# A change to a kernel

A Trainium2 kernel in Tile. Each change is traced through the code before it is run; then its result is given, and at the end why.

## The inputs

From the reference program:

~~~python
D_MODEL = 1024
BATCH = 1
SEQ = 512
DEPTH = 2
DEC_BATCH = 8
DEC_SEQ = 4
PAST_LEN = 2048
PAGE_SIZE = 128
HEAD_DIM = 64
N_MIXERS = 2
N_A_LAYERS = (DEPTH + 1) // 2
N_B_LAYERS = DEPTH // 2
WINDOWS = (128, 512, 2048)
DILATIONS = (1, 4, 16)
N_GROUPS = 3
GROUP_HEADS = 4
A_HEADS = N_GROUPS * GROUP_HEADS
A_KEYS = WINDOWS[0] // DILATIONS[0] + 1
A_QKV = 3 * A_HEADS * HEAD_DIM
A_OUT = GROUP_HEADS * HEAD_DIM
Q_BLOCK = 128
N_MEM = 256
MEM_HEADS = 4
MEM_W = MEM_HEADS * HEAD_DIM
RWKV_W = 3 * D_MODEL // 4
RWKV_HEADS = RWKV_W // HEAD_DIM
LORA_DECAY = 64
LORA_A = 64
C_SHIFT = 3 * RWKV_W + LORA_DECAY + LORA_A
GN_EPS = 64e-5
A_GATE = A_OUT + MEM_W
A_IN = A_QKV + MEM_W + A_GATE
B_GATE = RWKV_W + MEM_W
B_IN = C_SHIFT + MEM_W + B_GATE
N_BUCKETS = 32
MAX_DISTANCE = WINDOWS[-1]
RMS_EPS = 1e-6
NEG_INF = -1e30
SCALE = HEAD_DIM ** -0.5
kernel_name = "hybrid_dilated_rwkv7_memory_decoder_step"
~~~

The reference program's inputs, by name, type and shape:

~~~text
x_prompt: float32 [1, 512, 1024]
x_sample: float32 [8, 4, 1024]
mem_prompt: float32 [1, 256, 1024]
cache_mem_kv: float32 [2, 8, 256, 2, 4, 64]
cache_win0: float32 [1, 8, 128, 2, 4, 64]
cache_win1: float32 [1, 8, 512, 2, 4, 64]
cache_win2: float32 [1, 8, 2048, 2, 4, 64]
state_wkv: float32 [1, 8, 12, 64, 64]
state_shift: float32 [1, 8, 2432]
norm_pre: float32 [2, 1024]
norm_post: float32 [2, 1024]
norm_mem: float32 [2, 1024]
w_mem_kv: float32 [2, 1024, 512]
rel_bias: float32 [32, 12]
w_in_a: float32 [1, 1024, 3072]
w_out_a: float32 [1, 512, 1024]
w_in_b: float32 [1, 1024, 3712]
w_out_b: float32 [1, 1024, 1024]
rwkv_mu: float32 [1, 2432]
rwkv_w0: float32 [1, 768]
rwkv_w_up: float32 [1, 64, 768]
rwkv_a0: float32 [1, 768]
rwkv_a_up: float32 [1, 64, 768]
rwkv_k_k: float32 [1, 768]
rwkv_k_a: float32 [1, 768]
rwkv_r_k: float32 [1, 12, 64]
rwkv_ln_w: float32 [1, 768]
rwkv_ln_b: float32 [1, 768]
~~~

## The kernel

This version passes the check below. Parts that the changes do not touch are left out, as marked.

~~~python
import math
from contextlib import ExitStack
import numpy as np
import concourse.bass as bass
import concourse.bacc as bacc
import concourse.tile as tile
from concourse import mybir
import concourse.bass_utils as bass_utils
F32 = mybir.dt.float32
F32R = mybir.dt.float32r
AF = mybir.ActivationFunctionType
ALU = mybir.AluOpType
# ... lines 13 to 28 stand in the diff
HF = 272
HALF = (slice(0, HF), slice(HF, NT))
SCALE = 0.125
NEG = -1e30
N_BUCKETS, MAX_DISTANCE = 32, 2048
GORD = (1, 2, 0)
def _bucket(dist):
    dist = np.asarray(dist)
    exact = N_BUCKETS // 2
    d = np.maximum(dist, 1).astype(np.float32)
    large = exact + (np.log(d / np.float32(exact)) / np.float32(math.log(MAX_DISTANCE / exact))
                     * np.float32(N_BUCKETS - exact)).astype(np.int32)
    return np.where(dist < exact, dist, np.minimum(large, N_BUCKETS - 1))
def _constants():
    c = {}
    c["ident"] = np.eye(128, dtype=np.float32)
    c["flip"] = np.ascontiguousarray(np.eye(128, dtype=np.float32)[::-1])
    ohp = np.zeros((33, 9, 256), np.float32)
    for m in range(9):
        for x in range(255):
# ... lines 49 to 51 left out
            elif m == 7:
# ... lines 53 to 62 left out
    for t in range(4):
        for j, dil in enumerate((4, 16)):
# ... lines 65 to 74 left out
        for j, g in enumerate(GORD):
            for t2 in range(4):
                ok = t2 <= t if g == 0 else t2 == t
                for b in range(8):
                    col = 1152 + j * 32 + t2 * 8 + b
                    if ok:
                        ohs[_bucket((1, 4, 16)[g] * (t - t2)), t, col] = 1.0
                    bad[:, t, col] = 1.0
                    if ok:
                        bad[b, t, col] = 0.0
# ... lines 85 to 103 left out
    st, tt = np.arange(64)[:, None], np.arange(64)[None, :]
    c["mk"] = np.tile(np.concatenate([st < tt, st <= tt], 1).astype(np.float32), (2, 1))
    st, tt = np.arange(32)[:, None], np.arange(32)[None, :]
    mk = np.concatenate([st < tt, st <= tt], 1).astype(np.float32)
    same = np.tile(st // 4 == tt // 4, (1, 2))
    c["mks"] = np.tile(mk * same, (4, 1))
# ... lines 110 to 120 left out
PV = {}
# ... lines 122 to 124 left out
    PV[_name] = slice(_n, _n + _w)
    _n += _w
NPV = _n
class Ctx:
    pass
def _device(tc, I, O):
    nc = tc.nc
    es = ExitStack()
    def pool(stack, name, bufs=1, space=None, side=None):
# ... lines 134 to 146 left out
    def ps_t(name):
        return psum[0].tile([128, 512], F32, tag="t", bufs=2, name=name)
    def ps_q(name):
        return psum[0].tile([128, 512], F32, tag="q" if p1s else "t", bufs=1 if p1s else 2, name=name)
# ... lines 151 to 154 left out
    def ps_c(tag, name, bufs=1):
        return psum[0].tile([128, 512], F32, tag=tag, bufs=bufs, name=name)
    p0 = ExitStack()
    psum[0] = pool(p0, "ps0", 1, PSUM)
    ident = pc.tile([128, 128], F32, name="ident")
    pv = pc.tile([128, NPV], F32, name="pv")
# ... lines 161 to 163 left out
    mhalf = pc.tile([128, 1], F32, name="mhalf")
    nc.vector.memset(ones, 1.0)
    nc.vector.memset(mhalf, -0.5)
    def vec(name, j):
        s = PV[name]
        return pv[:, s.start + j:s.start + j + 1]
    def split_piece(src, name, hl=None, lo_eng=nc.gpsimd):
        raw = pw.tile([128, 512], F32, tag="raw", bufs=RAWB, name=f"raw_{name}")
        nc.sync.dma_start(raw, src)
        if hl is None:
            hi = pw.tile([128, 512], F32R, tag="hi", bufs=HB, name=f"hi_{name}")
            lo = pw.tile([128, 512], F32R, tag="lo", bufs=HB, name=f"lo_{name}")
        else:
            hi, lo = hl
# ... lines 178 to 180 left out
    def split_w(src, name, hl=None):
# ... lines 182 to 186 left out
    def mm3(ps, w, k0, xh, xl, nk, n):
        for kt in range(nk):
            hi, lo = w[(k0 + kt) // 4]
# ... lines 190 to 196 left out
    def rstd_of(acc, n, bank, name, out=None):
        nb = (n + 127) // 128
        rv = pn.tile([128, 2, 3], F32, tag="rv", name=f"rv_{name}")
# ... lines 200 to 206 left out
        rvx = pn.tile([128, 3, 128], F32, tag="rvx", bufs=1, name=f"rvx_{name}")
        nc.scalar.copy(rvx[:, 0:nb], rv[:, 1, 0:nb, None].to_broadcast([128, nb, 128]))
        ps = bank(f"rs_{name}")
# ... lines 210 to 220 left out
    def memory_in(l, pm, hl=None):
# ... lines 222 to 224 left out
        sq = []
# ... lines 226 to 243 left out
    def memory_kv(l, mh, ml, pm, kvpool):
        kT[l] = kvpool.tile([128, 2, 256], F32, name=f"mkT{l}")
        vM[l] = kvpool.tile([128, 2, 256], F32, name=f"mvM{l}")
        for mt in range(4):
# ... lines 248 to 250 left out
            if mt < 2:
                dst = kT[l][:, mt, :]
            else:
                dst = pm.tile([128, 256], F32, tag="mvT", bufs=2, name=f"mvT{l}{mt}")
# ... lines 255 to 271 left out
    kn = pl.tile([128, 3, 2, 32], F32, name="kn")
# ... lines 273 to 279 left out
        ps = [ps_mm(f"{name}h{h}") for h in range(2)]
        for i, (hi, lo) in enumerate(w):
# ... lines 282 to 289 left out
    with ExitStack() as pro:
        pm = pool(pro, "x", 1)
        for h in range(2):
            x = [pm.tile([128, 4, HF], F32, name=f"x{h}{i}") for i in range(2)]
            sq = []
            for i in range(2):
# ... lines 296 to 303 left out
                sq.append(pm.tile([128, 4, HF], F32, tag="sq", bufs=2, name=f"sq{h}{i}"))
# ... lines 305 to 347 left out
        pt = ps_t(f"vt{g}{f}")
# ... lines 349 to 353 left out
        pt = ps_t(f"vn{g}{f}")
# ... lines 355 to 357 left out
    def cross(l, qm, o, o0, pcache, pool):
        for f in range(2):
            for qb in range(4):
                n = f"x{l}{f}{qb}"
                if l:
                    S = [ps_t(f"S{n}{hh}") for hh in range(2)]
                else:
                    S = ps_s(f"S{n}")
                    S = [S[:, 0:512], S[:, 512:1024]]
# ... lines 367 to 370 left out
                P = pool.tile([128, 2, 256], F32, tag="xP", name=f"P{n}")
# ... lines 372 to 400 left out
        for bg in range(2):
            n = f"y{l}{bg}"
            S = (ps_t if l else ps_s)(f"S{n}")
# ... lines 404 to 413 left out
            P = pool.tile([128, 2, 256], F32, tag="xP", name=f"P{n}")[:, 0]
# ... lines 415 to 459 left out
    with ExitStack() as pro:
# ... lines 461 to 466 left out
        bv = pm.tile([4, 9 * 256], F32, name="bv")
# ... lines 468 to 510 left out
    def attention(f, pat):
        q, k = [qkv[0, g, f] for g in range(3)], [qkv[1, g, f] for g in range(3)]
        for c in range(4):
            po = ps_o(f"o{f}{c}")
            for hh in range(2):
# ... lines 516 to 518 left out
                S = ps_s(f"S{n}")
# ... lines 520 to 522 left out
                P = pat.tile([128, 768], F32, tag="P", bufs=2, name=f"P{n}")
# ... lines 524 to 534 left out
                for j in range(6):
                    dst = pa4[:, j * 128:j * 128 + 128] if j < 4 else pa2[:, j * 128 - 512:j * 128 - 384]
# ... lines 537 to 546 left out
    pss = ExitStack()
    pst = pool(pss, "st", 1, side="right")
    sP = [pst.tile([128, 1248], F32, name=f"sP{bg}") for bg in range(2)]
    def sample_keys(bg):
        for j in range(2):
            kc = [cc(f"kc{bg}{j}{b4}").rearrange("p (f r) -> p f r", f=2) for b4 in range(4)]
# ... lines 553 to 563 left out
        pt = ps_c("so", f"sA{bg}2")
# ... lines 565 to 569 left out
    def sample_softmax(bg):
        P = sP[bg]
        pt = ps_c("so", f"sC{bg}")
# ... lines 573 to 580 left out
        nc.scalar.activation(P, P, AF.Exp, bias=m1[:, 0:1], scale=1.0, accum_out=m1[:, 1:2])
# ... lines 582 to 584 left out
    def sample_turn(bg):
        P = sP[bg]
# ... lines 587 to 592 left out
        pt = ps_c("so", f"spn{bg}")
# ... lines 594 to 618 left out
        pt = ps_c("so", f"osel{bg}")
# ... lines 620 to 648 left out
        def evac(h, ps, j=j):
# ... lines 650 to 659 left out
    def squares(acc, src, mt, name):
        sq = po_.tile([128, HF], F32, tag="sqo", bufs=4, name=f"sqo{name}")
# ... lines 662 to 666 left out
    def product(h, mt):
# ... lines 668 to 670 left out
        hi, lo = wo[mt]
        ps = ps_mm(f"o0{mt}{h}")
# ... lines 673 to 676 left out
        nc.vector.tensor_scalar(z[h][:, mt], ps[:, :HF], vec("post0", mt), None, ALU.mult)
        return late
    def post(h, kt):
        xr = po_.tile([128, HF], F32, tag="xr", bufs=3, name=f"xr0{h}{kt}")
        nc.sync.dma_start(xr, I["x"][h][:, kt])
        nc.vector.tensor_tensor(z[h][:, kt], z[h][:, kt], rp[h], ALU.mult)
        (nc.vector if kt % 8 in RADD else nc.gpsimd).tensor_tensor(z[h][:, kt], z[h][:, kt], xr, ALU.add)
        nc.scalar.activation(xg[h][0][:, kt], z[h][:, kt], AF.Copy, scale=vec("pre1", kt))
        nc.vector.scalar_tensor_tensor(xg[h][1][:, kt], z[h][:, kt], vec("pre1", kt),
                                       xg[h][0][:, kt].bitcast(F32), ALU.mult, ALU.subtract)
# ... lines 687 to 698 left out
    rp[0] = rstd_of(acc[0], HF, ps_q, "p00")
# ... lines 700 to 712 left out
    rp[1] = rstd_of(acc[1], HF, ps_q, "p01")
# ... lines 714 to 719 left out
    late = [lambda h=h, acc=acc[h]: rstd_of(acc, HF, ps_q, f"x1{h}", rs[1][h]) for h in range(2)]
    pos.close()
    pbs.close()
    p0.close()
    p1 = ExitStack()
    otag[0] = "y"
    p1s.append(1)
    psum[0] = pool(p1, "ps1", 1, PSUM)
    rw = pool(p1, "rw", 1)
    mk = rw.tile([128, 128], F32, name="mk")
    mks = rw.tile([128, 64], F32, name="mks")
    smask = rw.tile([128, 8], F32, name="smask")
    bd1 = rw.tile([128, 128], F32, name="bd1")
    ind2 = rw.tile([128, 2], F32, name="ind2")
    hv = rw.tile([128, 4, 6], F32, name="hv")
    shout = rw.tile([128, 19, 9], F32, name="shout")
    for t, n in ((mk, "mk"), (mks, "mks"), (smask, "smask"), (bd1, "bd1"), (ind2, "ind2")):
        nc.sync.dma_start(t, I[n])
    nc.vector.tensor_scalar(hv[:, 0], pv[:, PV["w0"]], 0.5, None, ALU.mult)
# ... lines 739 to 744 stand in the diff
    pp = pool(pr, "prep", 1)
    sh0 = pp.tile([128, 19, 8], F32, name="sh0")
    scanm = pp.tile([128, NT], F32, name="scanm")
    lora = pp.tile([128, NT], F32, name="lora")
# ... lines 749 to 755 stand in the diff
        nc.gpsimd.memset(C[:, 0:1], 0.0)
        nc.gpsimd.tensor_copy(S[:, :, 0], sh0[:, m])
        def evac(h, ps):
            if late:
                late.pop(0)()
            if h == 0:
                nc.vector.tensor_tensor(C[:, 1:273], ps[:, :HF], rs[1][0], ALU.mult)
            else:
                nc.vector.tensor_tensor(C[:, 273:513], ps[:, :240], rs[1][1][:, 0:240], ALU.mult)
                nc.vector.tensor_tensor(S[:, :, 1:5], ps[:, 240:272].rearrange("p (b t) -> p b t", t=4),
                                        rs[1][1][:, 240:272].rearrange("p (b t) -> p b t", t=4), ALU.mult)
# ... lines 767 to 778 stand in the diff
        def evac(h, ps):
            s = uj[:, HALF[h]]
            if j >= 8:
                nc.vector.tensor_tensor(s, ps[:, :HF], rs[1][h], ALU.mult)
                return
            gt = pn.tile([128, HF], F32, tag="gt", name=f"gt1{j}{h}")
            nc.vector.scalar_tensor_tensor(s, ps[:, :HF], 0.5, rs[1][h], ALU.mult, ALU.mult)
            nc.scalar.activation(gt, s, AF.Tanh)
            nc.vector.scalar_tensor_tensor(s, gt, 1.0, s, ALU.add, ALU.mult)
# ... lines 788 to 924 stand in the diff
        Q0, Q1 = [slice(64 * hh, 64 * hh + 32) for hh in range(2)], [slice(64 * hh + 32, 64 * hh + 64) for hh in range(2)]
        d1 = pdr.tile([2, 32, 34, 32], F32, tag="d1", bufs=2, name=f"d1{g}")
        d2 = pdr.tile([2, 34, 32, 32], F32, tag="d2", bufs=2, name=f"d2{g}")
        TT = rw.tile([68, 32, 32], F32, tag="TT", bufs=1, name=f"TT{g}")
        N_ = SA[:, 0].rearrange("p j (c b t) -> p (j c) b t", b=2, t=32)
        for hh in range(2):
            for b, Q in enumerate((Q0, Q1)):
                nc.sync.dma_start(d1[hh][:, 16 * b:16 * b + 16], N_[Q[hh], :, b])
            nc.sync.dma_start(d1[hh][:, 32:34], SAs[Q0[hh]])
        for hh in range(2):
            nc.sync.dma_start(TT[34 * hh:34 * hh + 34], d1[hh].rearrange("s u t -> u s t"))
        nc.vector.memset(TT.rearrange("p s t -> p (s t)")[:, 0:1024:33], 1.0)
        for s in range(1, 31):
            w = 31 - s
            pd = rw.tile([68, 256], F32, tag="pd", bufs=1, name=f"pd{g}{s}")
            pd = pd[:, 0:s * w].rearrange("p (j t) -> p j t", t=w)
            nc.vector.tensor_tensor(pd, TT[:, s:s + 1, s + 1:32].to_broadcast([68, s, w]),
                                    TT[:, 0:s, s:s + 1].to_broadcast([68, s, w]), ALU.mult)
            nc.vector.tensor_tensor(TT[:, 0:s, s + 1:32], TT[:, 0:s, s + 1:32], pd, ALU.add)
        nc.sync.dma_start(d2.rearrange("h u j t -> (h u) j t"), TT)
        for hh in range(2):
            for b, Q in enumerate((Q0, Q1)):
                nc.sync.dma_start(N_[Q[hh], :, b], d2[hh, 16 * b:16 * b + 16].rearrange("u j t -> j u t"))
            nc.sync.dma_start(SAs[Q0[hh]], d2[hh, 32:34].rearrange("u j t -> j u t"))
        X = rw.tile([128, 16, 32], F32, tag="zx", bufs=2, name=f"X{g}")
        both = (nc.vector.tensor_copy, nc.scalar.copy)
        for step in range(3):
            pt = ps_q(f"X{g}{step}")
            for u in range(16):
                for hh in range(2):
                    cs = slice(32 * u, 32 * u + 32)
                    a, b = Q0[hh], Q1[hh]
                    if step == 0:
                        nc.tensor.matmul(pt[a, cs], N_[a, u, 0], ident[a, a], start=True, stop=True)
                    elif step == 1:
                        nc.tensor.matmul(pt[b, cs], N_[a, u, 1], X[a, u], start=True, stop=True)
                    else:
                        nc.tensor.matmul(pt[a, cs], X[b, u], N_[b, u, 1], start=True, stop=True)
            for hh in range(2):
# ... lines 964 to 976 stand in the diff
                for hh, r in enumerate(H2):
                    o_ = r if wide else Q0[hh]
                    w = 32 if wide else 64
                    nc.tensor.matmul(pt[o_, w * j:w * j + w], lhs[rows[hh], j], rhs[rows[hh], j], start=True, stop=True)
            if wide:
                nc.vector.tensor_copy(dst, pt[:, 0:64].rearrange("p (j t) -> p j t", j=2))
# ... lines 983 to 991 stand in the diff
        def norm(yps, n, name, out):
            st = rw.tile([128, 4, 8], F32, tag="gst", bufs=2, name=f"gst{g}{name}")
            y = rw.tile([128, 8, 64], F32, tag="yc", bufs=1, name=f"yc{g}{name}")[:, 0:n]
            y2 = rw.tile([128, 8, 64], F32, tag="zx", bufs=2, name=f"y2{g}{name}")[:, 0:n]
            yps = yps[:, 0:n * 64].rearrange("p (c v) -> p c v", v=64)
            nc.vector.tensor_reduce(st[:, 0, 0:n], yps, AX.X, ALU.add)
            nc.vector.scalar_tensor_tensor(y, st[:, 0, 0:n, None].to_broadcast([128, n, 64]), -1.0 / 64, yps,
                                           ALU.mult, ALU.add)
            nc.scalar.activation(y2, y, AF.Square)
            nc.vector.tensor_reduce(st[:, 1, 0:n], y2, AX.X, ALU.add)
            nc.vector.tensor_scalar(st[:, 2, 0:n], st[:, 1, 0:n], 1.0 / 64, 64e-5, ALU.mult, ALU.add)
            nc.gpsimd.tensor_tensor(st[:, 3, 0:n], st[:, 2, 0:n], mhalf.to_broadcast([128, n]), ALU.pow)
            nc.vector.tensor_tensor(y, y, st[:, 3, 0:n, None].to_broadcast([128, n, 64]), ALU.mult)
            pt = ps_q(f"gn{g}{name}")
            for c in range(n):
                for r in H2:
                    nc.tensor.matmul(pt[r, c * 64:c * 64 + 64], y[r, c, :], ident[r, r], start=True, stop=True)
            out(pt)
        def add_affine(p, src, cols, shape):
            o_ = bvs[p][:, cols]
# ... lines 1012 to 1017 stand in the diff
            S0 = rw.tile([128, 8, 64], F32, tag="S0", bufs=1, name=f"S0{n}")
            nc.sync.dma_start(S0, I["wkv"][p])
            pz = ps_q(f"z{n}")
            for x, Q in enumerate((Q0, Q1)):
                for hh, r in enumerate(H2):
                    nc.tensor.matmul(pz[Q[hh], :], AR[r, j, x, SM], S0[r].rearrange("p b v -> p (b v)"), start=True, stop=True)
            zt = rw.tile([128, 8, 64], F32, tag="zx", bufs=2, name=f"zt{n}")
            nc.vector.tensor_tensor(zt, pz.rearrange("p (b v) -> p b v", b=8),
                                    smask[:, :, None].to_broadcast([128, 8, 64]), ALU.mult)
            zr = rw.tile([128, 64], F32, tag="zr", bufs=2, name=f"zr{n}")
            zrs[j] = zr
            nc.vector.tensor_reduce(zr, zt.rearrange("p b v -> p v b"), AX.X, ALU.add)
            nc.gpsimd.tensor_tensor(S0, S0, DT[:, j, 8:16, None].to_broadcast([128, 8, 64]), ALU.mult)
            for hh in range(2):
                r0 = Q0[hh]
                nc.vector.tensor_tensor(UVs[r0, j], UVs[r0, j], zr[r0], ALU.add)
            UX = rw.tile([128, 8, 64], F32, tag="zx", bufs=2, name=f"UX{n}")
            nc.gpsimd.tensor_tensor(UX, UVs[:, j, None, :].to_broadcast([128, 8, 64]),
                                    smask[:, :, None].to_broadcast([128, 8, 64]), ALU.mult)
            pst = ps_q(f"st{n}")
            for r in H2:
                nc.tensor.matmul(pst[r, :], BKs[r, j], UX[r].rearrange("p b v -> p (b v)"), start=True, stop=True)
            nc.vector.tensor_tensor(S0, pst.rearrange("p (b v) -> p b v", b=8), S0, ALU.add)
            nc.sync.dma_start(O["wkv_s"][p], S0)
        def sample_y():
            yps = ps_q(f"ys{g}")
            for k in range(2):
                for q in QO:
                    hh, j = q // 2, q % 2
                    r, r1, rq = H2[hh], Q1[hh], slice(32 * q, 32 * q + 32)
                    if k == 0:
                        nc.tensor.matmul(yps[rq, 0:64], SRs[r, j], UVs[r, j], start=True, stop=False)
                    else:
                        nc.tensor.matmul(yps[rq, 0:64], ident[r1, r1], zrs[j][r1], start=False, stop=True)
            def out(pt):
# ... lines 1053 to 1058 stand in the diff
        def y_of(c, St):
            nonlocal yps
            a, b = [ab for ab in YB[g] if ab[0] <= c < ab[1]][0]
            if c == a:
                yps = ps_c("y", f"y{g}_{c}")
            for j in range(2):
                cs = slice(((c - a) * 2 + j) * 64, ((c - a) * 2 + j) * 64 + 64)
                for k in range(0 if c else 1, 3):
                    for r in H2:
                        lhs = AR[r, j, 1, CH[c]] if k == 0 else SR[r, 2 - k, j, CH[c]]
                        rhs = St[r, j] if k == 0 else UV[r, 2 - k, j, CH[c]]
                        nc.tensor.matmul(yps[r, cs], lhs, rhs, start=k == (0 if c else 1), stop=k == 2)
            if c == b - 1:
                def out(pt):
                    pt = pt[:, 0:(b - a) * 128].rearrange("p (c j t) -> p c j t", j=2, t=64)
                    for j in range(2):
                        add_affine(2 * g + j, pt[:, :, j], slice(64 * a, 64 * b), True)
                norm(yps, 2 * (b - a), f"{a}", out)
        for c in range(8):
            n = f"{g}_{c}"
            pz, pst = (t[:, (c % 4) * 128:(c % 4) * 128 + 128] for t in (zt, stt))
            for j in range(2):
                for r in H2:
                    nc.tensor.matmul(pst[r, 64 * j:64 * j + 64], BK[r, j, 1, CH[c]], UV[r, 1, j, CH[c]],
                                     start=j == 0, stop=False)
            if c:
                for j in range(2):
                    for r in H2:
                        nc.tensor.matmul(pz[r, 64 * j:64 * j + 64], AR[r, j, 0, CH[c]], St[r, j], start=True, stop=True)
                u = UV[:, 0, :, CH[c]]
                nc.vector.tensor_tensor(u, pz.rearrange("p (j v) -> p j v", j=2), u, ALU.add)
                Sd = rw.tile([128, 2, 64], F32, tag="Sd", bufs=2, name=f"Sd{n}")
                nc.gpsimd.tensor_tensor(Sd, St, DT[:, :, c:c + 1].to_broadcast([128, 2, 64]), ALU.mult)
            for j in range(2):
                for r in H2:
                    nc.tensor.matmul(pst[r, 64 * j:64 * j + 64], BK[r, j, 0, CH[c]], UV[r, 0, j, CH[c]],
                                     start=False, stop=j == 1)
            Sn = rw.tile([128, 2, 64], F32, tag="St", bufs=4, name=f"St{n}")
            sn = pst.rearrange("p (j v) -> p j v", j=2)
            if c:
                nc.vector.tensor_tensor(Sn, sn, Sd, ALU.add)
# ... lines 1100 to 1128 stand in the diff
    om1 = pxx.tile([128, 2, NT], F32, name="om1")
    kT[1] = pxx.tile([128, 2, 256], F32, name="mkT1r")
    vM[1] = pxx.tile([128, 2, 256], F32, name="mvM1r")
    nc.sync.dma_start(kT[1], mkd[0])
    nc.sync.dma_start(vM[1], mkd[1])
    nc.sync.dma_start(qm1, ud[8:10].rearrange("j p n -> p j n"))
    cross(1, qm1, om1, 0, pxx, pxx)
    h1 = xg_tiles("h1")
    def gated(j, hs=(0, 1)):
        if 0 in hs:
            us[j] = rw.tile([128, NT], F32, tag="u", bufs=2, name=f"ug{j}")
            nc.sync.dma_start(us[j], ud[j])
        for h in hs:
            uj = us[j][:, HALF[h]]
            if j >= 6:
                nc.vector.tensor_tensor(uj, uj, om1[:, j - 6, HALF[h]], ALU.mult)
            elif j >= 2:
                nc.vector.scalar_tensor_tensor(uj, bvs[j][:, HALF[h]], vec("lnb", j), uj, ALU.add, ALU.mult)
            nc.scalar.copy(h1[h][0][:, j], uj)
            nc.gpsimd.tensor_tensor(h1[h][1][:, j], uj, h1[h][0][:, j].bitcast(F32), ALU.subtract)
# ... lines 1149 to 1151 left out
    z = [rw.tile([128, 8, HF], F32, tag=t, bufs=2, name=f"z1{t}") for t in ("AR", "BK")]
    w2h = rw.tile([128, 4, 512], F32R, tag="UV", bufs=2, name="w2h")
    w2l = rw.tile([128, 4, 512], F32R, tag="SR", bufs=2, name="w2l")
    for m in range(4):
        split_piece(I["w_out_b"][8 + m], f"o1c{m}", (w2h[:, m], w2l[:, m]))
        wb = split_piece(I["w_out_b"][12 + m], f"o1b{m}")
        for i in range(2):
            mt = 2 * m + i
            wa = split_piece(I["w_out_b"][mt], f"o1a{mt}")
            for h in range(2):
                ps = ps_mm(f"o1{mt}{h}")
                for k, kt in enumerate((0, 1, 2, 3, 6, 7)):
                    hi, lo = wa if k < 4 else wb
                    a = k * 128 if k < 4 else (2 * i + k - 4) * 128
                    mm1(ps, hi[:, a:a + 128], lo[:, a:a + 128], h1[h][0][:, kt, :], h1[h][1][:, kt, :], HF, k == 0, k == 5)
                (nc.scalar.copy if h else nc.vector.tensor_copy)(z[h][:, mt], ps[:, :HF])
    xrs = [rw.tile([128, 8, HF], F32, tag=t, bufs=2, name=f"xr1{t}") for t in ("AR", "BK")]
    for h in range(2):
# ... lines 1170 to 1172 left out
        acc = ps_c("z" if h else "st", f"ssz1{h}")
        late = []
        for mt in range(8):
# ... lines 1176 to 1180 left out
            nc.vector.tensor_tensor(z[h][:, mt], z[h][:, mt], ps[:, :HF], ALU.add)
            sq = pxx.tile([128, HF], F32, tag="sqo", bufs=3, name=f"sqo1{mt}{h}")
            nc.scalar.activation(sq, z[h][:, mt], AF.Square)
            late.append((sq, mt))
            if mt:
                sq, m = late.pop(0)
                add_squares(acc, sq, HF, m == 0, False)
        add_squares(acc, late[0][0], HF, False, True)
        rp = rstd_of(acc, HF, ps_t, f"p1{h}")
        for kt in range(8):
            nc.vector.scalar_tensor_tensor(z[h][:, kt], z[h][:, kt], vec("post1", kt), rp, ALU.mult, ALU.mult)
# ... lines 1192 to 1197 left out
_OUT = {
# ... lines 1199 to 1207 left out
def _wtiles(w):
    K, M = w.shape
    return w.reshape(K // 128, 128, M // 128, 128).transpose(2, 1, 0, 3).reshape(M // 128, 128, K)
def kernel(**inputs):
    a = {k: np.asarray(v) for k, v in inputs.items()}
    I = dict(_CONST)
# ... lines 1214 to 1254 left out
    G = {n: np.asarray(r[f"out_{n}"]) for n in _OUT}
    global DBG
    DBG = G
    mk = G["memkv"].reshape(2, 512, 256).transpose(0, 2, 1).reshape(2, 1, 256, 2, 4, 64)
# ... lines 1259 to 1268 left out
~~~

## The check

Each version is built for the chip and then run in the instruction-level simulator with its race detector on. The run must end, and the outputs must be finite and agree with the reference within bounds. A version can fail by a data race, a semaphore race, a deadlock, NaN or inf, wrong values, a read of memory that it has not written, or a refusal by the build. The simulator fills memory that was never written with NaN and refuses most reads of bytes that still belong to an earlier tile. Tile gives a tile its slot at its first write; tiles of one tag take their slots in the order in which the code first writes them, while other ready work may be reordered; a deadlock over slots is found when the kernel is built.

## Change 1, to the kernel above

~~~diff
--- before.py
+++ after.py
@@ -13,16 +13,17 @@
 AX = mybir.AxisListType
 PSUM = bass.MemoryType.PSUM
 DRAM = bass.MemoryType.DRAM
-TMPB = 7
+TMPB = 8
 RAWB = 2
 PD = 2
 RADD = (0, 3, 6)
-GORDER = (8, 9, 0, 1, 2, 3, 6, 7, 4, 5)
-FILL = (1, 1, 0, 0)
+GORDER = (0, 1, 8, 9, 2, 3, 6, 7, 4, 5)
+COLB = 5
+PLAN = """D0 K0 R0 V0 D1 K1 S0 R1 V1 S1 C0 D2 K2 R2 V2 C0 C0 P0 C0 C0 P0 C0 C0 P0 C0 C0 C0 D3 K3 S2 R3 V3 S3 C1
+D4 K4 R4 V4 C1 C1 P1 C1 C1 P1 C1 C1 P1 C1 C1 C1 D5 K5 S4 R5 V5 S5 C2 C2 C2 P2 C2 C2 P2 C2 C2 P2 C2 C2 C2"""
 HB = 2
 KB = 4
 CCB = 5
-SAMP = (1, 2, 4)
 YB = (((0, 4), (4, 8)),) * 2 + (((0, 4), (4, 6), (6, 8)),)
 QO = (0, 2, 1, 3)
 NT = 544
@@ -739,6 +740,8 @@
     nc.vector.tensor_scalar(hv[:, 1], pv[:, PV["a0"]], 0.5, None, ALU.mult)
     nc.vector.tensor_scalar(hv[:, 2], pv[:, PV["ka"]], 0.5, None, ALU.mult)
     nc.vector.tensor_scalar(hv[:, 3], pv[:, PV["ka"]], -0.5, 1.0, ALU.mult, ALU.add)
+    mu1 = rw.tile([128, 19], F32, name="mu1")
+    nc.vector.tensor_scalar(mu1, pv[:, PV["mu"]], -1.0, 1.0, ALU.mult, ALU.add)
     CD = -0.5 * math.exp(-0.5)
     bvs = []
     pr = ExitStack()
@@ -749,7 +752,9 @@
     for t, n in ((sh0, "sh0"), (scanm, "scanm")):
         nc.sync.dma_start(t, I[n])
     def tmp(name):
-        return pp.tile([128, 553], F32, tag="tmp", bufs=TMPB, name=name)
+        return pp.tile([128, NT], F32, tag="tmp", bufs=TMPB, name=name)
+    def col(name):
+        return pp.tile([128, NT], F32, tag="col", bufs=COLB, name=name)
     def column(m, out):
         C = pp.tile([128, 553], F32, tag="C", bufs=2, name=f"C{m}")
         S = C[:, 513:553].rearrange("p (b t) -> p b t", t=5)
@@ -767,12 +772,11 @@
         proj(I["w_in_b"][m], f"b{m}", evac)
         nc.gpsimd.tensor_copy(shout[:, m, 0:1], C[:, 512:513])
         nc.gpsimd.tensor_copy(shout[:, m, 1:9], S[:, :, 4])
-        d = tmp(f"d{m}")
-        nc.gpsimd.tensor_tensor(d[:, 0:552], C[:, 0:552], C[:, 1:553], ALU.subtract)
-        nc.vector.scalar_tensor_tensor(out[:, 0:512], d[:, 0:512], vec("mu", m), C[:, 1:513], ALU.mult, ALU.add)
-        nc.vector.scalar_tensor_tensor(out[:, 512:544].rearrange("p (b t) -> p b t", t=4),
-                                       d[:, 513:553].rearrange("p (b t) -> p b t", t=5)[:, :, 0:4], vec("mu", m),
-                                       S[:, :, 1:5], ALU.mult, ALU.add)
+        so = out[:, 512:544].rearrange("p (b t) -> p b t", t=4)
+        nc.scalar.activation(out[:, 0:512], C[:, 1:513], AF.Copy, scale=mu1[:, m:m + 1])
+        nc.scalar.activation(so, S[:, :, 1:5], AF.Copy, scale=mu1[:, m:m + 1])
+        nc.vector.scalar_tensor_tensor(out[:, 0:512], C[:, 0:512], vec("mu", m), out[:, 0:512], ALU.mult, ALU.add)
+        nc.vector.scalar_tensor_tensor(so, S[:, :, 0:4], vec("mu", m), so, ALU.mult, ALU.add)
     ud = pdr.tile([10, 128, NT], F32, name="ud")
     def gate(j):
         uj = rw.tile([128, NT], F32, tag="u", bufs=2, name=f"u1{j}")
@@ -788,137 +792,150 @@
         proj(I["w_in_b"][21 + j if j < 8 else 11 + j], f"b1{j}_", evac)
         nc.sync.dma_start(ud[j], uj)
     left = list(GORDER)
-    def fill(n):
-        for _ in range(n):
-            if left:
-                gate(left.pop(0))
     column(18, lora)
-    fill(FILL[-1])
     nc.scalar.activation(lora[0:64], lora[0:64], AF.Tanh)
     H2 = (slice(0, 64), slice(64, 128))
     CH = [slice(64 * c, 64 * c + 64) for c in range(8)]
     SM = slice(512, NT)
-    def prep(g, st):
-        st.AR = rw.tile([128, 2, 2, NT], F32, tag="AR", bufs=2, name=f"AR{g}")
-        st.BK = rw.tile([128, 2, 2, NT], F32, tag="BK", bufs=2, name=f"BK{g}")
-        st.SA = rw.tile([128, 2, 2, 512], F32, tag="SA", bufs=1, name=f"SA{g}")
-        st.SR = rw.tile([128, 2, 2, 512], F32, tag="SR", bufs=2, name=f"SR{g}")
-        st.UV = rw.tile([128, 2, 2, 512], F32, tag="UV", bufs=2, name=f"UV{g}")
-        st.BKs = rw.tile([128, 2, 64], F32, tag="BKs", bufs=2, name=f"BKs{g}")
-        st.UVs = rw.tile([128, 2, 64], F32, tag="UVs", bufs=2, name=f"UVs{g}")
-        st.SAs = rw.tile([128, 2, 32], F32, tag="SAs", bufs=2, name=f"SAs{g}")
-        st.SRs = rw.tile([128, 2, 32], F32, tag="SRs", bufs=2, name=f"SRs{g}")
-        st.DT = rw.tile([128, 2, 16], F32, tag="DT", bufs=2, name=f"DT{g}")
-        AR, BK, SA, SR, UV, DT = st.AR, st.BK, st.SA, st.SR, st.UV, st.DT
-        for j in range(2):
-            p = 2 * g + j
-            n = f"{p}"
-            A_, R_ = AR[:, j, 0], AR[:, j, 1]
-            B_, K_ = BK[:, j, 0], BK[:, j, 1]
-            tw, ta = tmp(f"tw{n}")[:, :NT], tmp(f"ta{n}")[:, :NT]
-            wl = pp.tile([128, 128], F32, tag="wl", bufs=2, name=f"wl{n}")
-            nc.sync.dma_start(wl, I["wl"][p])
-            for k, (dst, hb) in enumerate(((tw, 0), (ta, 1))):
-                r = slice(64 * k, 64 * k + 64)
-                for h in range(2):
-                    ps = ps_t(f"lo{n}{k}{h}")
-                    nc.tensor.matmul(ps[:, :HF], wl[r, :], lora[r, HALF[h]], start=True, stop=True)
-                    nc.scalar.activation(dst[:, HALF[h]], ps[:, :HF], AF.Tanh, bias=hv[:, hb, p:p + 1], scale=0.5)
-            L, Lx = tmp(f"L{n}")[:, :NT], tmp(f"Lx{n}")[:, :NT]
-            nc.vector.tensor_scalar(tw, tw, CD, CD, ALU.mult, ALU.add)
-            nc.vector.tensor_tensor_scan(L, scanm, tw, 0.0, ALU.mult, ALU.add)
-            nc.gpsimd.tensor_tensor(Lx, L, tw, ALU.subtract)
-            nc.scalar.activation(R_, L, AF.Exp)
-            nc.scalar.activation(A_, Lx, AF.Exp)
-            nc.scalar.activation(B_, L, AF.Exp, scale=-1.0)
-            nc.gpsimd.tensor_copy(DT[:, j, 0:8], R_[:, 63:512:64])
-            nc.gpsimd.tensor_copy(DT[:, j, 8:16], R_[:, 515:NT:4])
-            xk = tmp(f"xk{n}")[:, :NT]
-            column(6 + p, xk)
-            fill(FILL[g])
-            kk, sq, kf = tmp(f"kk{n}")[:, :NT], tmp(f"sq{n}")[:, :NT], tmp(f"kf{n}")[:, :NT]
-            nc.scalar.activation(kk, xk, AF.Copy, scale=vec("kk", p))
-            nc.scalar.activation(sq, xk, AF.Square, scale=vec("kk", p))
-            pss = ps_t(f"kn{n}")
-            for t in range(5):
-                w = 128 if t < 4 else 32
-                nc.tensor.matmul(pss[0:w, 2 * t:2 * t + 2], sq[:, t * 128:t * 128 + w], ind2, start=True, stop=True)
-            rv = pp.tile([128, 2, 10], F32, tag="rv", bufs=2, name=f"rv{n}")
-            nc.vector.memset(rv[:, 0, 8:10], 1.0)
-            nc.vector.tensor_scalar(rv[:, 0, 0:8], pss[:, 0:8], 1e-24, None, ALU.max)
-            nc.vector.tensor_scalar(rv[0:32, 0, 8:10], pss[0:32, 8:10], 1e-24, None, ALU.max)
-            nc.gpsimd.tensor_tensor(rv[:, 1], rv[:, 0], mhalf.to_broadcast([128, 10]), ALU.pow)
-            rvx = pp.tile([128, 10, 64], F32, tag="rvx", bufs=1, name=f"rvx{n}")
-            nc.scalar.copy(rvx, rv[:, 1, :, None].to_broadcast([128, 10, 64]))
-            rvx = rvx.rearrange("p t f -> p (t f)")
-            pb1, pb2 = ps_t(f"kb{n}"), ps_t(f"kc{n}")
-            for t in range(5):
-                w = 128 if t < 4 else 32
-                dst = pb1[:, t * 128:t * 128 + 128] if t < 4 else pb2[:, 0:32]
-                nc.tensor.matmul(dst, rvx[0:w, t * 128:t * 128 + 128], ident[0:w, 0:w],
-                                 start=True, stop=True)
-            nc.vector.tensor_scalar(kf, ta, hv[:, 2, p:p + 1], hv[:, 3, p:p + 1], ALU.mult, ALU.add)
-            nc.gpsimd.tensor_tensor(kf, xk, kf, ALU.mult)
-            nc.vector.tensor_tensor(kk[:, 0:512], kk[:, 0:512], pb1, ALU.mult)
-            nc.vector.tensor_tensor(kk[:, 512:544], kk[:, 512:544], pb2[:, 0:32], ALU.mult)
-            nc.vector.scalar_tensor_tensor(ta, ta, 1.0, kk, ALU.add, ALU.mult)
-            nc.vector.tensor_tensor(K_, kf, B_, ALU.mult)
-            nc.vector.scalar_tensor_tensor(B_, ta, 0.5, B_, ALU.mult, ALU.mult)
-            nc.vector.scalar_tensor_tensor(A_, kk, -1.0, A_, ALU.mult, ALU.mult)
-            xr = tmp(f"xr{n}")[:, :NT]
-            column(p, xr)
-            fill(FILL[g])
-            nc.vector.tensor_tensor(R_, xr, R_, ALU.mult)
-            nc.vector.scalar_tensor_tensor(xr, xr, vec("rk", p), kf, ALU.mult, ALU.mult)
-            xv = tmp(f"xv{n}")[:, :NT]
-            column(12 + p, xv)
-            fill(FILL[g])
-            bv = rw.tile([128, NT], F32, tag="bv", bufs=4, name=f"bv{n}")
-            bvs.append(bv)
+    sts, qs = [Ctx() for _ in range(3)], [Ctx() for _ in range(6)]
+    def decay(p):
+        g, j, n, st, q = p // 2, p % 2, f"{p}", sts[p // 2], qs[p]
+        if j == 0:
+            st.AR = rw.tile([128, 2, 2, NT], F32, tag="AR", bufs=2, name=f"AR{g}")
+            st.BK = rw.tile([128, 2, 2, NT], F32, tag="BK", bufs=2, name=f"BK{g}")
+            st.DT = rw.tile([128, 2, 16], F32, tag="DT", bufs=2, name=f"DT{g}")
+        AR, BK, DT = st.AR, st.BK, st.DT
+        A_, R_ = AR[:, j, 0], AR[:, j, 1]
+        B_, K_ = BK[:, j, 0], BK[:, j, 1]
+        tw, ta, L, Lx = (tmp(f"{x}{n}") for x in ("tw", "ta", "L", "Lx"))
+        q.tw, q.ta, q.L, q.Lx = tw, ta, L, Lx
+        wl = pp.tile([128, 128], F32, tag="wl", bufs=2, name=f"wl{n}")
+        nc.sync.dma_start(wl, I["wl"][p])
+        for k, (dst, hb) in enumerate(((tw, 0), (ta, 1))):
+            r = slice(64 * k, 64 * k + 64)
             for h in range(2):
-                ps = ps_t(f"bo{n}{h}")
-                nc.tensor.matmul(ps[:, :HF], bd1, xr[:, HALF[h]], start=True, stop=True)
-                nc.vector.tensor_tensor(bv[:, HALF[h]], ps[:, :HF], xv[:, HALF[h]], ALU.mult)
-            def by_token(src0, src1, dst, dsts, name):
-                for x, src in enumerate((src0, src1)):
-                    pt = ps_t(f"{name}{n}{x}")
-                    for cs in CH:
-                        for r in H2:
-                            nc.tensor.matmul(pt[r, cs], src[r, cs], ident[r, r], start=True, stop=True)
-                    nc.scalar.copy(dst(x), pt)
-                pt = ps_t(f"{name}{n}s")
-                for x, src in enumerate((src0, src1)):
-                    for hh, r in enumerate(H2):
-                        q = 64 * hh + 32 * x
-                        nc.tensor.matmul(pt[q:q + 32, 0:64], src[r, SM], ident[r, r], start=True, stop=True)
-                nc.scalar.copy(dsts, pt[:, 0:64])
-            by_token(A_, xv, lambda x: UV[:, x, j], st.UVs[:, j], "av")
-            for c in range(0, 8, 2):
-                pt = ps_t(f"sc{n}{c}")
-                for i in range(2):
-                    for x in range(2):
-                        for r in H2:
-                            a = (2 * i + x) * 128
-                            nc.tensor.matmul(pt[r, a:a + 128], BK[r, j, x, CH[c + i]], AR[r, j, :, CH[c + i]],
-                                             start=True, stop=True)
-                pt = pt.rearrange("p (c x k t) -> p x c k t", x=2, k=2, t=64)
-                for dst, k in ((SA, 0), (SR, 1)):
-                    nc.vector.tensor_tensor(dst[:, :, j, 64 * c:64 * c + 128].rearrange("p x (c t) -> p x c t", c=2),
-                                            pt[:, :, :, k], mk[:, None, None, 64 * k:64 * k + 64].to_broadcast([128, 2, 2, 64]),
-                                            ALU.mult)
-            pt = ps_t(f"sc{n}s")
-            for x in range(2):
+                ps = ps_t(f"lo{n}{k}{h}")
+                nc.tensor.matmul(ps[:, :HF], wl[r, :], lora[r, HALF[h]], start=True, stop=True)
+                nc.scalar.activation(dst[:, HALF[h]], ps[:, :HF], AF.Tanh, bias=hv[:, hb, p:p + 1], scale=0.5)
+        nc.vector.tensor_scalar(tw, tw, CD, CD, ALU.mult, ALU.add)
+        nc.vector.tensor_tensor_scan(L, scanm, tw, 0.0, ALU.mult, ALU.add)
+        nc.gpsimd.tensor_tensor(Lx, L, tw, ALU.subtract)
+        nc.scalar.activation(R_, L, AF.Exp)
+        nc.scalar.activation(A_, Lx, AF.Exp)
+        nc.scalar.activation(B_, L, AF.Exp, scale=-1.0)
+        nc.gpsimd.tensor_copy(DT[:, j, 0:8], R_[:, 63:512:64])
+        nc.gpsimd.tensor_copy(DT[:, j, 8:16], R_[:, 515:NT:4])
+    def keys(p):
+        g, j, n, st, q = p // 2, p % 2, f"{p}", sts[p // 2], qs[p]
+        AR, BK, DT = st.AR, st.BK, st.DT
+        A_, R_ = AR[:, j, 0], AR[:, j, 1]
+        B_, K_ = BK[:, j, 0], BK[:, j, 1]
+        xk = q.xk = col(f"xk{n}")
+        column(6 + p, xk)
+        kk, sq, kf, ta = q.tw, q.L, q.Lx, q.ta
+        nc.scalar.activation(kk, xk, AF.Copy, scale=vec("kk", p))
+        nc.scalar.activation(sq, xk, AF.Square, scale=vec("kk", p))
+        pss = ps_t(f"kn{n}")
+        for t in range(5):
+            w = 128 if t < 4 else 32
+            nc.tensor.matmul(pss[0:w, 2 * t:2 * t + 2], sq[:, t * 128:t * 128 + w], ind2, start=True, stop=True)
+        rv = pp.tile([128, 2, 10], F32, tag="rv", bufs=2, name=f"rv{n}")
+        nc.vector.memset(rv[:, 0, 8:10], 1.0)
+        nc.vector.tensor_scalar(rv[:, 0, 0:8], pss[:, 0:8], 1e-24, None, ALU.max)
+        nc.vector.tensor_scalar(rv[0:32, 0, 8:10], pss[0:32, 8:10], 1e-24, None, ALU.max)
+        nc.gpsimd.tensor_tensor(rv[:, 1], rv[:, 0], mhalf.to_broadcast([128, 10]), ALU.pow)
+        rvx = pp.tile([128, 10, 64], F32, tag="rvx", bufs=1, name=f"rvx{n}")
+        nc.scalar.copy(rvx, rv[:, 1, :, None].to_broadcast([128, 10, 64]))
+        rvx = rvx.rearrange("p t f -> p (t f)")
+        pb1, pb2 = ps_t(f"kb{n}"), ps_t(f"kc{n}")
+        for t in range(5):
+            w = 128 if t < 4 else 32
+            dst = pb1[:, t * 128:t * 128 + 128] if t < 4 else pb2[:, 0:32]
+            nc.tensor.matmul(dst, rvx[0:w, t * 128:t * 128 + 128], ident[0:w, 0:w],
+                             start=True, stop=True)
+        nc.vector.tensor_scalar(kf, ta, hv[:, 2, p:p + 1], hv[:, 3, p:p + 1], ALU.mult, ALU.add)
+        nc.gpsimd.tensor_tensor(kf, xk, kf, ALU.mult)
+        nc.vector.tensor_tensor(kk[:, 0:512], kk[:, 0:512], pb1, ALU.mult)
+        nc.vector.tensor_tensor(kk[:, 512:544], kk[:, 512:544], pb2[:, 0:32], ALU.mult)
+        nc.vector.scalar_tensor_tensor(ta, ta, 1.0, kk, ALU.add, ALU.mult)
+        nc.vector.tensor_tensor(K_, kf, B_, ALU.mult)
+        nc.vector.scalar_tensor_tensor(B_, ta, 0.5, B_, ALU.mult, ALU.mult)
+        nc.vector.scalar_tensor_tensor(A_, kk, -1.0, A_, ALU.mult, ALU.mult)
+    def receptance(p):
+        g, j, n, st, q = p // 2, p % 2, f"{p}", sts[p // 2], qs[p]
+        AR, BK, DT = st.AR, st.BK, st.DT
+        A_, R_ = AR[:, j, 0], AR[:, j, 1]
+        B_, K_ = BK[:, j, 0], BK[:, j, 1]
+        xr = q.xr = col(f"xr{n}")
+        column(p, xr)
+        nc.vector.tensor_tensor(R_, xr, R_, ALU.mult)
+        nc.vector.scalar_tensor_tensor(xr, xr, vec("rk", p), q.Lx, ALU.mult, ALU.mult)
+    def values(p):
+        g, j, n, st, q = p // 2, p % 2, f"{p}", sts[p // 2], qs[p]
+        q.xv = col(f"xv{n}")
+        column(12 + p, q.xv)
+        bv = rw.tile([128, NT], F32, tag="bv", bufs=4, name=f"bv{n}")
+        bvs.append(bv)
+        xr, xv = q.xr, q.xv
+        for h in range(2):
+            ps = ps_t(f"bo{n}{h}")
+            nc.tensor.matmul(ps[:, :HF], bd1, xr[:, HALF[h]], start=True, stop=True)
+            nc.vector.tensor_tensor(bv[:, HALF[h]], ps[:, :HF], xv[:, HALF[h]], ALU.mult)
+    def scores(p):
+        g, j, n, st, q = p // 2, p % 2, f"{p}", sts[p // 2], qs[p]
+        if j == 0:
+            st.SA = rw.tile([128, 2, 2, 512], F32, tag="SA", bufs=1, name=f"SA{g}")
+            st.SR = rw.tile([128, 2, 2, 512], F32, tag="SR", bufs=2, name=f"SR{g}")
+            st.UV = rw.tile([128, 2, 2, 512], F32, tag="UV", bufs=2, name=f"UV{g}")
+            st.BKs = rw.tile([128, 2, 64], F32, tag="BKs", bufs=2, name=f"BKs{g}")
+            st.UVs = rw.tile([128, 2, 64], F32, tag="UVs", bufs=2, name=f"UVs{g}")
+            st.SAs = rw.tile([128, 2, 32], F32, tag="SAs", bufs=2, name=f"SAs{g}")
+            st.SRs = rw.tile([128, 2, 32], F32, tag="SRs", bufs=2, name=f"SRs{g}")
+        AR, BK, DT = st.AR, st.BK, st.DT
+        A_, R_ = AR[:, j, 0], AR[:, j, 1]
+        B_, K_ = BK[:, j, 0], BK[:, j, 1]
+        xv = q.xv
+        UV, SA, SR = st.UV, st.SA, st.SR
+        def by_token(src0, src1, dst, dsts, name):
+            for x, src in enumerate((src0, src1)):
+                pt = ps_t(f"{name}{n}{x}")
+                for cs in CH:
+                    for r in H2:
+                        nc.tensor.matmul(pt[r, cs], src[r, cs], ident[r, r], start=True, stop=True)
+                nc.scalar.copy(dst(x), pt)
+            pt = ps_t(f"{name}{n}s")
+            for x, src in enumerate((src0, src1)):
                 for hh, r in enumerate(H2):
                     q = 64 * hh + 32 * x
-                    nc.tensor.matmul(pt[q:q + 32, 0:64], BK[r, j, x, SM], AR[r, j, :, SM], start=True, stop=True)
-            for dst, k in ((st.SAs, 0), (st.SRs, 1)):
-                nc.vector.tensor_tensor(dst[:, j], pt[:, 32 * k:32 * k + 32], mks[:, 32 * k:32 * k + 32], ALU.mult)
-            for x in range(2):
-                bs = BK[:, j, x, 0:512].rearrange("p (c t) -> p c t", t=64)
-                (nc.gpsimd if x else nc.vector).tensor_tensor(bs, bs, DT[:, j, 0:8, None].to_broadcast([128, 8, 64]), ALU.mult)
-            bs = BK[:, j, :, SM].rearrange("p k (b t) -> p k b t", t=4)
-            nc.gpsimd.tensor_tensor(bs, bs, DT[:, j, None, 8:16, None].to_broadcast([128, 2, 8, 4]), ALU.mult)
-            by_token(B_, K_, lambda x: BK[:, j, x, 0:512], st.BKs[:, j], "bk")
+                    nc.tensor.matmul(pt[q:q + 32, 0:64], src[r, SM], ident[r, r], start=True, stop=True)
+            nc.scalar.copy(dsts, pt[:, 0:64])
+        by_token(A_, xv, lambda x: UV[:, x, j], st.UVs[:, j], "av")
+        for c in range(0, 8, 2):
+            pt = ps_t(f"sc{n}{c}")
+            for i in range(2):
+                for x in range(2):
+                    for r in H2:
+                        a = (2 * i + x) * 128
+                        nc.tensor.matmul(pt[r, a:a + 128], BK[r, j, x, CH[c + i]], AR[r, j, :, CH[c + i]],
+                                         start=True, stop=True)
+            pt = pt.rearrange("p (c x k t) -> p x c k t", x=2, k=2, t=64)
+            for dst, k in ((SA, 0), (SR, 1)):
+                nc.vector.tensor_tensor(dst[:, :, j, 64 * c:64 * c + 128].rearrange("p x (c t) -> p x c t", c=2),
+                                        pt[:, :, :, k], mk[:, None, None, 64 * k:64 * k + 64].to_broadcast([128, 2, 2, 64]),
+                                        ALU.mult)
+        pt = ps_t(f"sc{n}s")
+        for x in range(2):
+            for hh, r in enumerate(H2):
+                q = 64 * hh + 32 * x
+                nc.tensor.matmul(pt[q:q + 32, 0:64], BK[r, j, x, SM], AR[r, j, :, SM], start=True, stop=True)
+        for dst, k in ((st.SAs, 0), (st.SRs, 1)):
+            nc.vector.tensor_tensor(dst[:, j], pt[:, 32 * k:32 * k + 32], mks[:, 32 * k:32 * k + 32], ALU.mult)
+        for x in range(2):
+            bs = BK[:, j, x, 0:512].rearrange("p (c t) -> p c t", t=64)
+            (nc.gpsimd if x else nc.vector).tensor_tensor(bs, bs, DT[:, j, 0:8, None].to_broadcast([128, 8, 64]), ALU.mult)
+        bs = BK[:, j, :, SM].rearrange("p k (b t) -> p k b t", t=4)
+        nc.gpsimd.tensor_tensor(bs, bs, DT[:, j, None, 8:16, None].to_broadcast([128, 2, 8, 4]), ALU.mult)
+        by_token(B_, K_, lambda x: BK[:, j, x, 0:512], st.BKs[:, j], "bk")
     def recur(g, st):
         AR, BK, SA, SR, UV, DT = st.AR, st.BK, st.SA, st.SR, st.UV, st.DT
         BKs, UVs, SAs, SRs = st.BKs, st.UVs, st.SAs, st.SRs
@@ -964,13 +981,13 @@
                 a, b = Q0[hh], Q1[hh]
                 src, dst = (a, X[a]) if step == 0 else (b, X[b]) if step == 1 else (a, N_[a, :, 1])
                 both[hh](dst, pt[src].rearrange("p (u t) -> p u t", t=32))
-        def pair_product(name, lhs, rhs, dst, eng):
+        def pair_product(name, lhs, rhs, dst, eng, tags):
             for j in range(2):
-                pt = ps_q(f"{name}{g}{j}")
+                pt = ps_c(tags[j], f"{name}{g}{j}")
                 for cs in CH:
                     for r in H2:
                         nc.tensor.matmul(pt[r, cs], lhs(j)[r, cs], rhs(j)[r, cs], start=True, stop=True)
-                eng(dst(j), pt)
+                eng[j](dst(j), pt)
         def sample_product(name, lhs, rhs, rows, wide, dst):
             pt = ps_q(f"{name}{g}s")
             for j in range(2):
@@ -983,9 +1000,9 @@
             else:
                 for hh in range(2):
                     both[hh](dst[Q0[hh]], pt[Q0[hh], 0:128].rearrange("p (j t) -> p j t", j=2))
-        pair_product("w", lambda j: UV[:, 0, j], lambda j: SA[:, 0, j], lambda j: AR[:, j, 0, 0:512], nc.vector.tensor_copy)
-        pair_product("q", lambda j: SA[:, 1, j], lambda j: UV[:, 1, j], lambda j: UV[:, 0, j], nc.scalar.copy)
-        pair_product("v", lambda j: SA[:, 0, j], lambda j: UV[:, 0, j], lambda j: UV[:, 0, j], nc.scalar.copy)
+        pair_product("w", lambda j: UV[:, 0, j], lambda j: SA[:, 0, j], lambda j: AR[:, j, 0, 0:512], both, "qz")
+        pair_product("q", lambda j: SA[:, 1, j], lambda j: UV[:, 1, j], lambda j: UV[:, 0, j], both, ("st", "y"))
+        pair_product("v", lambda j: SA[:, 0, j], lambda j: UV[:, 0, j], lambda j: UV[:, 0, j], both, "qz")
         sample_product("w", UVs, SAs, Q0, True, AR[:, :, 0, SM])
         sample_product("q", SAs, UVs, Q1, False, UVs)
         sample_product("v", SAs, UVs, Q0, False, UVs)
@@ -1012,6 +1029,7 @@
             o_ = o_.rearrange("p (c t) -> p c t", t=64) if shape else o_
             nc.vector.scalar_tensor_tensor(o_, src, vec("lnw", p), o_, ALU.mult, ALU.add)
         zrs = {}
+        st.sample = lambda x: sample(x) if x < 2 else sample_y()
         def sample(j):
             p = 2 * g + j
             n = f"s{p}"
@@ -1053,6 +1071,7 @@
                 for j in range(2):
                     add_affine(2 * g + j, pt[:, 32 * j:32 * j + 32], SM, False)
             norm(yps, 1, "s", out)
+        yield
         St = rw.tile([128, 2, 64], F32, tag="St", bufs=4, name=f"St{g}i")
         zt, stt = ps_c("z", f"z{g}"), ps_c("st", f"st{g}")
         yps = None
@@ -1100,29 +1119,35 @@
                 y_of(c - 1, Sp)
             else:
                 nc.vector.tensor_copy(Sn, sn)
-            if c == SAMP[0]:
-                sample(0)
-            if c == SAMP[1]:
-                sample(1)
-            if c == SAMP[2]:
-                sample_y()
             Sp, St = St, Sn
+            yield
         y_of(7, Sp)
         nc.sync.dma_start(O["wkv_p"][g], St)
         if g == 0:
             for j in range(2):
-                uj = rw.tile([128, NT], F32, tag="u", bufs=2, name=f"ue{j}")
-                nc.sync.dma_start(uj, ud[j])
-                nc.vector.scalar_tensor_tensor(uj, bvs[j], vec("lnb", j), uj, ALU.add, ALU.mult)
-                nc.sync.dma_start(ud[j], uj)
-    sts = [Ctx() for _ in range(3)]
-    for g in range(3):
-        prep(g, sts[g])
-        if g == 2:
-            nc.sync.dma_start(O["shift"], shout)
-            pr.close()
-        recur(g, sts[g])
-    fill(10)
+                for h in range(2):
+                    uj = rw.tile([128, HF], F32, tag="ue", bufs=2, name=f"ue{j}{h}")
+                    nc.sync.dma_start(uj, ud[j][:, HALF[h]])
+                    nc.vector.scalar_tensor_tensor(uj, bvs[j][:, HALF[h]], vec("lnb", j), uj, ALU.add, ALU.mult)
+                    nc.sync.dma_start(ud[j][:, HALF[h]], uj)
+        yield
+    chain, part = [recur(g, sts[g]) for g in range(3)], [0, 0, 0]
+    for token in PLAN.split():
+        k, i = token[0], int(token[1:] or 0)
+        if k in "DKRVS":
+            dict(D=decay, K=keys, R=receptance, V=values, S=scores)[k](i)
+            if token == "S5":
+                nc.sync.dma_start(O["shift"], shout)
+                pr.close()
+        elif k == "G":
+            gate(left.pop(0))
+        elif k == "C":
+            next(chain[i])
+        elif k == "P":
+            sts[i].sample(part[i])
+            part[i] += 1
+    while left:
+        gate(left.pop(0))
     pxs = ExitStack()
     pxx = pool(pxs, "cross1", 1)
     qm1 = pxx.tile([128, 2, NT], F32, name="qm1")
~~~

### Trace

1. The hunks in order.
- Constants: `TMPB` 7→8, `COLB = 5`, `GORDER` now starts 0, 1, 8, 9, `FILL` and `SAMP` go, and `PLAN` is new.
- `mu1`: [128, 19] in pool `rw`.
- `tmp` shrinks from 553 to 544 columns, and a new tag `col` has 5 slots.
- `column`: the difference tile `d` goes, replaced by two ScalarE copies scaled by `mu1` and two VectorE updates in place.
- `fill` goes, and with it every gate call inside the preparation.
- `prep` splits into `decay`, `keys`, `receptance`, `values` and `scores`.
- `pair_product` takes PSUM tags "q", "z", "st" and "y", and a pair of engines.
- `st.sample` is added, `recur` becomes a generator, and the `SAMP` calls go.
- The g == 0 tail uses `ue` halves in a new tag over `ud[0]` and `ud[1]`.
- The driver walks `PLAN`, then runs `while left: gate(...)`.

2. `column`, arithmetic and coverage. The old value is (prev − cur)·mu + cur. The new one is cur·(1 − mu) + prev·mu, the same within rounding. `mu1[:, m:m + 1]` comes from `tensor_scalar(mu1, pv[:, PV["mu"]], -1.0, 1.0, ...)`. `column` reaches m = 18, and `mu1` has 19 columns. C[:, 0] is set by the memset, C[:, 1:273] by h = 0, and C[:, 273:513] and S[:, :, 1:5] by h = 1. S[:, :, 0] comes from `sh0`. `out[:, 0:512]` is written by ScalarE and then updated by VectorE at identical addresses, and Tile sees both accesses. The S view for sample b starts at 513 + 5b, so C[:, 0:512] never touches it. The bytes read are all written.

3. Operand legality. A Copy ACTIVATE with a [128,1] scale pointer is legal, since the Trainium skill's ScalarE page allows scale as a pointer operand. The VectorE updates have two SBUF tensor inputs, both starting at partition 0, so the different-quadrant case does not arise.

4. Slots of `tmp`. `decay(p)` writes tw, ta, L and Lx, which is 4 of 8 slots. For p = 0 the last readers are `keys(0)` (tw, ta, L) and `receptance(0)` (`q.Lx`). D1 takes slots 5–8. D2 reuses p = 0's slots after R0, and D5 reuses p = 3's after R3. Every release is made by instructions written before the reuse, so no cycle forms.

5. Slots of `col`. The order is xk0, xr0, xv0, xk1, xr1, xv1, xk2. The sixth, xv1, takes xk0's slot, and xk0's last reader is in K0. xr0 is last read in V0, before K2. xv0 is last read in S0, and its slot is next wanted by xr2, after S1. For p = 4, K4 is the 13th tile and reuses the 8th, xr2, last read in V2. That is sound too.

6. Which yields does `PLAN` reach? The generator yields once after the solve, 8 times in `for c in range(8)`, and once at the end, so 10 `next` calls complete the tail. C0 occurs once after S1, then 2, 2, 2 and 3 times around the P0 tokens, which is 10. C1 occurs 1 + 2 + 2 + 2 + 3 = 10 times. C2 occurs 3 + 2 + 2 + 3 = 10 times. No StopIteration arises. Each P group has 3 calls with part = 0, 1, 2, giving sample(0), sample(1) and sample_y. `st.sample` is bound before the first yield, so it exists by the first P0. `zrs` is filled by x = 0 and 1 before `sample_y` reads it.

7. Tiles shared across groups. AR has 2 slots: AR2 is taken at D4, after the tenth C0. SA has 1 slot: SA1 is taken at S2. SA0 is read only in the solve and the products, which run in the first C0. SA2 comes at S4, after the first C1. `bv` has 4 slots: bv4 at V4 needs bv0, last read in the g == 0 tail at the tenth C0, which is earlier. None of these waits points forward.

8. PSUM tags. `pair_product` "w" uses q and z, "q" uses st and y, and "v" uses q and z, all at bufs=1. Within one group each is evacuated by `eng[j](dst(j), pt)` before the next use of its tag. `zt` and `stt` are allocated only after the first yield. The first C1 follows the tenth C0, so group 0's z, st and y tiles are finished. Every matmul of `pair_product` has start=True and disjoint columns or quadrants. Product "q" reads SA[:, 1] and UV[:, 1] and writes UV[:, 0]. Product "w" read UV[:, 0] earlier, and Tile orders that write after the read. Nothing conflicts.

9. Name shadowing in `scores`: `q = 64 * hh + 32 * x` rebinds q, but `xv = q.xv` is read before it, and `by_token` has its own local q. This is harmless.

10. Space. `tmp` goes from 7·2212 = 15484 to 8·2176 = 17408 bytes, `col` adds 10880, and `ue` adds 2·1088 = 2176. That is about 15 KiB more per partition. The total cannot be formed, because many allocations are in left-out lines. Some risk of a refusal remains.

11. Who writes `ud[0]` and `ud[1]` before the g == 0 tail reads them? The tail has `nc.sync.dma_start(uj, ud[j][:, HALF[h]])`, then `uj = (bvs[j] + lnb) * uj`, then a store back. The printed writers of ud are `nc.sync.dma_start(ud[j], uj)` in `gate(j)` and this tail. In the old code `fill(FILL[g])` ran three times for each of two pairs with FILL[0] = 1. That issued gates 8, 9, 0, 1, 2, 3 before `recur(0)`.

12. Where are the gates now? The driver calls one only on `elif k == "G"`. Reading both lines of `PLAN`, the letters are D, K, R, V, S, C and P, with no G token. `left` therefore still holds all ten entries when the walk ends, and gates 0 and 1 are first issued in `while left`. Moving 0 and 1 to the front of `GORDER` does not help. The tenth C0 stands just before D3, well ahead of any gate. `ud` is a fresh DRAM tile, `pdr.tile([10, 128, NT], F32, name="ud")`. For j = 0, h = 0 the tail loads columns 0:272 of ud[0], which nobody has written. Tile builds dependencies from trace order, so the later gate(0) store becomes a write after this read and can never precede it. The fault holds on every schedule.

13. What follows from it. The tail multiplies unwritten bytes and stores them. Then gate(0) and gate(1) overwrite ud[0] and ud[1] with plain gate values. The normalised group-0 output is lost from `gated(0)` and `gated(1)`, because the printed branch multiplies `bvs[j]` only for j >= 2. Even if the unwritten read were tolerated, the values would be wrong.

14. Weighing. The slot order, PSUM tags, generator counts and mixing arithmetic hold. The read of `ud[0]` before any write is certain and is met during the g == 0 tail. NaN on the way and wrong final values are the later faces of the same fault. A space refusal is possible but unsupported by the printed sizes. The forecast is a read of never-written memory.

Verdict before the run: it reads memory that it has not written, or goes out of bounds (chance of passing: 3 in 100).

### Result

The version produced NaN or inf.

~~~text
NonfiniteError: ud_4189 has 34816 nan elements, 100%
~~~

## Trying a fix

Steps 11 and 12 found this: `ud_4189` is the `ud` tile, and 34816 = 128 · 272 elements is one `HALF` load of the tail. The repair needs two `G` tokens before the tenth `C0`, because `GORDER` begins 0, 1. Placed after `V2`, they precede the open chunk chain.

~~~diff
--- before.py
+++ after.py
@@ -20,5 +20,5 @@
 GORDER = (0, 1, 8, 9, 2, 3, 6, 7, 4, 5)
 COLB = 5
-PLAN = """D0 K0 R0 V0 D1 K1 S0 R1 V1 S1 C0 D2 K2 R2 V2 C0 C0 P0 C0 C0 P0 C0 C0 P0 C0 C0 C0 D3 K3 S2 R3 V3 S3 C1
+PLAN = """D0 K0 R0 V0 D1 K1 S0 R1 V1 S1 C0 D2 K2 R2 V2 G G C0 C0 P0 C0 C0 P0 C0 C0 P0 C0 C0 C0 D3 K3 S2 R3 V3 S3 C1
 D4 K4 R4 V4 C1 C1 P1 C1 C1 P1 C1 C1 P1 C1 C1 C1 D5 K5 S4 R5 V5 S5 C2 C2 C2 P2 C2 C2 P2 C2 C2 P2 C2 C2 C2"""
 HB = 2
~~~

Both stores to `ud[0]` and `ud[1]` now precede the tail in trace order, so its loads wait for written data and no later gate overwrites its result. The other eight gates still run before `ud` is read again. The tiles of tag `u` are released by each store, and no pool grows. The build already passed with this space. A wrong value elsewhere that the NaN hid remains the main risk. Chance of passing: 88 in 100.

The patched version passed the check.

The pass confirms that the two gates issued before the group-0 tail close the fault, and that the NaN hid no second fault that the check reports; the patched version was not run on a chip. The patch cures the fault and takes back no part of the change. The two tokens could also stand elsewhere before the tenth `C0`, for instance beside `V0` and `V1`.

## Why change 1 failed

A load takes what was stored before it in trace order, and Tile makes a store traced later wait for that load. Before the change, the `fill(FILL[g])` calls inside `prep` traced gates 0 and 1 ahead of `recur(0)`. A chip (not run) would be harmed too: the tail would use stale bytes, and the late gates would overwrite its result. The code settles this.

The trace in hindsight. The forecast was right on the cause, but not on the form of the failure: it expected a read of never-written memory, and the run reported NaN. Step 12 decided it, with step 11 naming the writers. Step 14 ranks "NaN on the way and wrong final values" as "later faces"; NaN was in fact the reported failure. Step 10 left the space total open because of left-out lines; the build reached simulation, and the patched version keeps the same tiles and passes, so that doubt closes. The loss of output that step 13 describes belongs to the same fault and does not arise in the patched version.

To carry over. When a written schedule string replaces calls inside the code, count each token kind that the driver handles, and check that every DRAM row that is read has its write traced before the read, the reads in a generator's tail included. An unwritten DRAM tile may surface here as NaN in that tile, not as a refused read.
